# A change to a kernel

A Trainium2 kernel in raw Bass. Each change is traced through the code before it is run; then its result is given, and at the end why.

## The inputs

From the reference program:

~~~python
D_MODEL = 1024
BATCH = 1
SEQ = 2048
DEPTH = 1
EPS = 1e-6
GLA_HEADS = 4
GLA_DK = 48
GLA_DV = 96
GLA_QK_WIDTH = GLA_HEADS * GLA_DK
GLA_WIDTH = GLA_HEADS * GLA_DV
GLA_RANK = 16
GLA_GATE_NORM = 16.0
GLA_CHUNK = 64
FOX_HEADS = 6
FOX_DH = 64
FOX_WIDTH = FOX_HEADS * FOX_DH
FOX_BLOCK = 128
MEM_LEN = 256
MEM_HEADS = 4
MEM_DH = 64
MEM_WIDTH = MEM_HEADS * MEM_DH
MIX_WIDTH = GLA_WIDTH + FOX_WIDTH + MEM_WIDTH
IN_SPLITS = (GLA_QK_WIDTH, GLA_QK_WIDTH, GLA_WIDTH, GLA_RANK, GLA_WIDTH,
             FOX_WIDTH, FOX_WIDTH, FOX_WIDTH, FOX_HEADS, FOX_WIDTH,
             MEM_WIDTH, MEM_WIDTH)
IN_COLS = sum(IN_SPLITS)
kernel_name = "hymba_gla_fox_memory_block"
_drawn_inputs = setup_inputs
def setup_inputs(seed: int = 0) -> dict:
    key = jax.random.key(seed)
    ks = jax.random.split(key, 14)
    f32 = jnp.float32
    nrm = lambda k, s: jax.random.normal(k, s, f32)
    return {
        "x": nrm(ks[0], (BATCH, SEQ, D_MODEL)),
        "mem": nrm(ks[1], (BATCH, MEM_LEN, D_MODEL)),
        "norm_g": 1.0 + 0.02 * nrm(ks[2], (DEPTH, D_MODEL)),
        "w_in": nrm(ks[3], (DEPTH, D_MODEL, IN_COLS)) * D_MODEL ** -0.5,
        "w_alpha_up": nrm(ks[4], (DEPTH, GLA_RANK, GLA_QK_WIDTH)) * GLA_RANK ** -0.5,
        "b_alpha": 0.1 * nrm(ks[5], (DEPTH, GLA_QK_WIDTH)),
        "b_forget": 2.0 + 0.5 * nrm(ks[6], (DEPTH, FOX_HEADS)),
        "gla_norm_g": 1.0 + 0.02 * nrm(ks[7], (DEPTH, GLA_DV)),
        "mem_norm_g": 1.0 + 0.02 * nrm(ks[8], (DEPTH, D_MODEL)),
        "w_mem_kv": nrm(ks[9], (DEPTH, D_MODEL, 2 * MEM_WIDTH)) * D_MODEL ** -0.5,
        "w_out": nrm(ks[10], (DEPTH, MIX_WIDTH, D_MODEL)) * MIX_WIDTH ** -0.5,
        "final_norm_g": 1.0 + 0.02 * nrm(ks[11], (D_MODEL,)),
    }
def setup_inputs(seed=0):
    import zlib
    import numpy as np
    out = dict(_drawn_inputs(seed))
    spreads = {}
    factors = {'norm_g': 3.728,
     'b_alpha': 3.483,
     'gla_norm_g': 8.0,
     'mem_norm_g': 8.0,
     'final_norm_g': 2.829}
    for name, (base, spread) in spreads.items():
        noise = np.random.default_rng([zlib.crc32(name.encode()), seed]).standard_normal(out[name].shape)
        drawn = base * np.exp(spread * noise) if base else spread * noise
        out[name] = __import__('jax').numpy.asarray(drawn.astype(out[name].dtype))
    for name, factor in factors.items():
        out[name] = (out[name] * factor).astype(out[name].dtype)
    return out
~~~

## The kernel

This version passes the check below. Parts that the changes do not touch are left out, as marked.

~~~python
import concourse.bass as bass
from concourse import mybir
from contextlib import ExitStack
F32 = mybir.dt.float32
F32R = mybir.dt.float32r
BF16 = mybir.dt.bfloat16
ALU = mybir.AluOpType
ACT = mybir.ActivationFunctionType
AX = mybir.AxisListType
P = 128
D = 1024
T = 2048
M = 256
KT = D // P
TT = T // P
EPS = 1e-6
CH = 512
NCH = T // CH
GLA_H, GLA_DK, GLA_DV, GLA_R, GLA_C, GLA_GATE = 4, 48, 96, 16, 64, 16.0
FOX_H, DH = 6, 64
MEM_H = 4
MIX_T = 8
TOK_C = FOX_H * DH + FOX_H + GLA_R
FGLR = FOX_H + GLA_R
NSPLIT, NGATE, NRAW = 8, 8, 6
# ... lines 26 to 29 left out
HI, LO = 0, 1
PASSES = [(HI, HI), (HI, LO), (LO, HI)]
class Scratch:
    def __init__(self, nc):
        def dram(name, shape, dt):
            return nc.dram_tensor(name, shape, dt).ap()
        self.split = dram("scr_split", [NSPLIT, 2, P, T], F32)
        self.gates = dram("scr_gates", [NGATE, P, T], F32)
        self.raw = dram("scr_raw", [NRAW * P, T], F32)
        self.fox_v = dram("scr_fox_v", [FOX_H, P, TT, 2 * DH], F32)
        self.mem_k = dram("scr_mem_k", [2, 2, P, M], F32)
        self.mem_v = dram("scr_mem_v", [MEM_H, P, 2, 2 * DH], F32)
        self.lr = dram("scr_lr", [GLA_R, T], F32)
        self.gla_b = dram("scr_gla_b", [64 + GLA_DK, 2, T], F32)
        self.crow = dram("scr_crow", [4, FOX_H, T], F32)
        self.mix = dram("scr_mix", [TT, P, MIX_T, P], F32)
class Pools:
    def __init__(self, nc, ctx, tag, clears=False, cleared=None):
        self.nc, self.ctx, self.tag = nc, ctx, tag
        self.cleared = [] if clears else cleared
        if clears:
            ctx.callback(self.clear)
# ... lines 52 to 54 left out
    def sb(self, name, shape, dt=F32, side="left"):
        return self.ctx.enter_context(self.nc.sbuf_tensor(f"{self.tag}_{name}", shape, dt, side=side))
    def ps(self, name, shape, dt=F32):
        return self.ctx.enter_context(self.nc.psum_tensor(f"{self.tag}_{name}", shape, dt))
    def sem(self, name):
        if self.cleared is None:
            return self.ctx.enter_context(self.nc.semaphore(f"{self.tag}_{name}"))
        sem = self.nc.alloc_semaphore(f"{self.tag}_{name}")
# ... lines 63 to 66 left out
    def __init__(self, nc, ctx):
        k = Pools(nc, ctx, "all")
        self.ident = k.sb("ident", [P, P])
        self.ident_b = k.sb("ident_b", [P, P], BF16)
        self.fox_mask = k.sb("fox_mask", [P, P], BF16)
        self.gla_mask = k.sb("gla_mask", [P, 4, P])
        self.made = k.sem("made")
    def make(self, pool):
        made, fox_mask, gla_mask = self.made, self.fox_mask, self.gla_mask
# ... lines 76 to 91 left out
    ident = consts.ident
# ... lines 93 to 96 left out
    ctx = ExitStack()
# ... lines 98 to 105 left out
        tps = [k.ps(f"tps{i}", [P, 4, P]) for i in range(2)] + tokens.tps
        kps, vps = k.ps("kps", [P, MT, M]), tokens.vps
        x_loaded0, x_loaded1, g_loaded, w_loaded0, w_loaded1, filled, squared, mean_done, rstd_done, normed = map(
            k.sem, "x_loaded0 x_loaded1 g_loaded w_loaded0 w_loaded1 filled squared mean_done rstd_done normed".split())
        transposed, hi_done, lo_done, w_hi, w_lo, k_done, ev_hi, ev_lo, stored = map(
            k.sem, "transposed hi_done lo_done w_hi w_lo k_done ev_hi ev_lo stored".split())
        x_loaded, w_loaded = (x_loaded0, x_loaded1), (w_loaded0, w_loaded1)
# ... lines 113 to 118 left out
            def _(sp):
                for t in range(MT):
                    sp.dma_start(x[:, t, :], mem[0, t * P:(t + 1) * P, :]).then_inc(x_loaded[t], 16)
                sp.dma_start(g[:, :], mem_norm_g[0].partition_broadcast(P)).then_inc(g_loaded, 16)
                for n in range(2):
                    ks = slice(half_k * n, half_k * (n + 1))
                    sp.dma_start(w[:, ks, :], w_mem_kv[0].rearrange("(k p) n -> p k n", p=P)[:, ks, :]
                                 ).then_inc(w_loaded[n], 16)
                tokens.first_loads(sp)
                sp.wait_ge(ev_lo, 1)
                for i in range(MT):
                    for part in (HI, LO):
                        sp.dma_start(scr.mem_k[i, part], kst[part][:, i, :].bitcast(F32)).then_inc(stored, 16)
                sp.wait_ge(stored, 16 * 2 * MT)
# ... lines 133 to 187 left out
            def _(pool):
                consts.make(pool)
                pool.memset(half[:, :], -0.5).then_inc(filled, 1)
                pool.memset(tokens.half[:, :], -0.5).then_inc(filled, 1)
                pool.wait_ge(filled, 2)
                pool.wait_ge(mean_done, 1)
                nc.gpsimd.tensor_tensor(rstd[:, :], ms[:, :], half[:, :], ALU.pow).then_inc(rstd_done, 1)
                for kk in range(tokens.EARLY):
                    tokens.split_weights(pool, kk)
                    if kk == 1:
                        tokens.scale(pool, 0)
                    if kk == 2:
                        tokens.rstds(pool, 0)
                        tokens.rstds(pool, 1)
# ... lines 202 to 233 left out
        self.nc, self.scr, self.ident, self.norm_g, self.w_tok = nc, scr, ident, norm_g, w_tok
        self.x_t, self.x_cols = x[0].rearrange("(t p) d -> t p d", p=P), x_cols
        k, r = Pools(nc, ctx, "tok"), Pools(nc, ctx_steps, "tok")
        self.g = r.sb("g", [P, KT], side="right")
        self.xin = opening.raw_weights
        self.ssq, self.mean, self.rstd = (r.sb(n, [P, TT], side="right") for n in ("ssq", "mean", "rstd"))
        self.half = r.sb("half", [P, 1], side="right")
        self.w_raw = [r.sb(f"wraw{s}", [P, TOK_C], side="right") for s in range(self.RAW)]
        self.w = [r.sb(f"w{i}", [P, KT, TOK_C], F32R, side="right") for i in (HI, LO)]
        base = nc.sbuf_base
        self.slot = [[k.sb(f"slot{s}{i}", [P, KT, P], F32R) for i in (HI, LO)] for s in range(2)]
        self.xT = [nc.alloc_sbuf_tensor_at(f"tok_xT{b}", [P, KT, P], F32, offset=base + 4 * D * b) for b in range(self.XT)]
        self.tps = [k.ps(f"tps{c}", [P, 4, P]) for c in range(2)]
        self.cols_loaded = [k.sem(f"cols_loaded{s}") for s in range(2)]
        self.v_stored = [k.sem(f"v_stored{s}") for s in range(2)]
        self.w_col_hi, self.w_col_lo, self.projected = k.sem("w_col_hi"), k.sem("w_col_lo"), k.sem("projected")
# ... lines 250 to 253 left out
        self.junk = k.ps("junk", [P, 2 * CH])
# ... lines 255 to 257 left out
        self.x_loaded = [k.sem(f"x_loaded{s}") for s in range(2)]
        self.xT_loaded = [k.sem(f"xT_loaded{b}") for b in range(self.XT)]
        self.w_loaded = [k.sem(f"w_loaded{s}") for s in range(self.RAW)]
# ... lines 261 to 264 left out
    def parts(self, t):
        return [slice(kk, kk + 2) for kk in range(0, KT, 2)] if t == 0 else [slice(0, KT)]
    def parts_before(self, t):
        return sum(len(self.parts(i)) for i in range(t))
# ... lines 269 to 275 left out
        for kk in range(KT):
# ... lines 277 to 335 left out
def project_tokens(nc, scr, tk, hT, fglr, w_cols):
    V = FOX_H * DH
    slot, w = tk.slot, tk.w
    ctx = ExitStack()
    with ctx:
# ... lines 341 to 349 left out
        with nc.Block() as block:
# ... lines 351 to 374 left out
            def _(act):
                tk.high_part(nc.scalar, hT, 0)
                for t in range(MT):
                    values, parts = memory_values(t)
                    act.wait_ge(tk.memory_values, t + 1)
                    nc.scalar.activation(parts[:, :, HI, :], values, ACT.Copy).then_inc(tk.memory_hi, 1)
                tk.squares(nc.scalar, 2)
                for t in range(TT + 1):
                    if t:
                        act.wait_ge(multiplied, t)
                        act.wait_ge(v_stored[(t - 1) % 2], 16 * ((t - 1) // 2 + 1))
                        nc.scalar.activation(vst[(t - 1) % 2][:, :, HI, :], heads(t - 1), ACT.Copy).then_inc(v_hi, 1)
                    if t + 1 < TT:
                        tk.high_part(nc.scalar, hT, t + 1)
                    if t + 3 < TT:
                        tk.squares(nc.scalar, t + 3)
# ... lines 391 to 412 left out
            def _(pool):
                tk.split_weights(nc.gpsimd, tk.EARLY)
                tk.scale(nc.gpsimd, 1)
                for kk in range(tk.EARLY + 1, KT):
                    tk.split_weights(nc.gpsimd, kk)
                tk.rstds(nc.gpsimd, 2)
                for t in range(TT):
                    if t + 2 < TT:
                        tk.scale(nc.gpsimd, t + 2)
                    if t + 3 < TT:
                        tk.rstds(nc.gpsimd, t + 3)
                pool.wait_ge(tk.lo_done, tk.parts_before(TT - 2))
                pool.wait_ge(tk.cols_loaded[0], 16)
                nc.gpsimd.tensor_scalar(slot[0][HI][:, :, :], tk.raw_column(0), 1.0, 1.0, ALU.mult, ALU.mult
                                        ).then_inc(tk.w_col_hi, 1)
                pool.wait_ge(tk.w_col_hi, 1)
                nc.gpsimd.tensor_tensor(slot[0][LO][:, :, :], tk.raw_column(0), slot[0][HI][:, :, :].bitcast(F32),
                                        ALU.subtract).then_inc(tk.w_col_lo, 1)
            @block.tensor
            def _(pe):
# ... lines 433 to 478 left out
def columns_and_linear_attention(nc, scr, ident, gla_mask, opening, tk, hT, fglr, w_cols, b_forget, w_alpha_up, b_alpha,
# ... lines 480 to 494 left out
    QT, MB = CH // P, M // P
    MSCALE = DH ** -0.5
    turns = [(2 * r + e, g) for r in range(MEM_H // 2) for g in range(NCH) for e in range(2)]
    ctx = ExitStack()
    with ctx:
        k = Pools(nc, ctx, "cg")
        w_raw = [tk.raw_column(s) for s in range(2)]
# ... lines 502 to 511 left out
        with rows_ctx:
            kr = Pools(nc, rows_ctx, "rows")
            rT, a_full = kr.sb("rT", [FGLR, T]), kr.sb("a", [FOX_H, T])
            parts = [kr.sb(f"part{i}", [FOX_H, T], F32R) for i in (HI, LO)]
# ... lines 516 to 534 left out
            on, mx = kg.sb("on", [P, GV]), [kg.sb(f"mx{s}", [P, 3, P]) for s in range(2)]
# ... lines 536 to 540 left out
        prob = [k.sb(f"prob{s}", [P, QT, M]) for s in range(2)]
# ... lines 542 to 546 left out
        sps, mtps, mops = ([k.ps(f"{n}{s}", [P, CH]) for s in range(2)] for n in ("sps", "mtps", "mops"))
        w_hi, w_lo, projected, v_stored = tk.w_col_hi, tk.w_col_lo, tk.projected, tk.v_stored
# ... lines 549 to 572 left out
        cols_loaded, stored, m_stored = tk.cols_loaded, opening.stored, opening.memory_stored
# ... lines 574 to 577 left out
        raw = scr.raw.rearrange("(j p) t -> j p t", p=P)
        with nc.Block() as block:
            @block.sync
            def _(sp):
                def load_inputs(n):
                    s, cols = n % 2, slice(n * P, (n + 1) * P)
# ... lines 584 to 602 left out
                def load_gate(n):
                    if n >= 2:
                        sp.wait_ge(mixed, n - 1)
                    if n % NCH == 0:
                        last = NCH * (NRAW + 2) + n // NCH
# ... lines 608 to 613 left out
                def store_unit(u):
                    j, c = divmod(u, NCH)
                    cols, s = slice(c * CH, (c + 1) * CH), u % 2
# ... lines 617 to 754 left out
            def _(pe):
# ... lines 756 to 904 left out
            def _(act):
# ... lines 906 to 935 left out
                def squares(n):
# ... lines 937 to 940 left out
                    for h in range(GLA_H):
                        cols = slice(h * GLA_DV, (h + 1) * GLA_DV)
# ... lines 943 to 969 left out
                def memory_exponentials(t):
# ... lines 971 to 974 left out
                    for i in range(QT):
# ... lines 976 to 979 left out
                        nc.scalar.activation(prob[t % 2][:, i, :], sps[i // 2][:, (i % 2) * M:(i % 2 + 1) * M], ACT.Exp,
                                             bias=nm[t % 2][:, i:i + 1], scale=MSCALE,
                                             accum_out=rsum[t % 2][:, i:i + 1]).then_inc(m_expd, 1)
# ... lines 983 to 1014 left out
            def _(dve):
# ... lines 1016 to 1058 left out
                def mask(n):
# ... lines 1060 to 1072 left out
                def advance_states(n):
# ... lines 1074 to 1077 left out
                    for e in range(2):
                        m = 2 * n + e
                        for p in range(PAIRS):
                            if m:
                                dve.wait_ge(state_done, 2 * PAIRS * (m - 1) + 2 * p + 2)
                            for h in range(2):
                                rows = slice(HB * h, HB * h + GLA_DK)
                                cols = slice(h * GLA_DV, (h + 1) * GLA_DV)
# ... lines 1086 to 1090 left out
                def gated(n):
# ... lines 1092 to 1185 left out
            def _(pool):
# ... lines 1187 to 1320 left out
class Ring:
    def __init__(self, it, per):
        self.it, self.per = it, per
    def at(self, n):
        return self.it * self.per + n
class Opening:
    TILES = ("qa", "qb", "ka", "kb", "v")
    LOADS = 9
    def __init__(self, nc, ctx):
        k = Pools(nc, ctx, "open")
        base = nc.sbuf_base
        self.tile = k.sb("tile", [P, len(self.TILES), CH], F32R)
        self.zeroed, self.filled, self.loaded = k.sem("zeroed"), k.sem("filled"), k.sem("loaded")
        self.raw_weights = [nc.alloc_sbuf_tensor_at(f"open_raw{s}", [P, D], F32, offset=base + 4 * D * s) for s in range(2)]
        self.stored, self.memory_stored = [k.sem(f"stored{s}") for s in range(2)], k.sem("memory_stored")
# ... lines 1336 to 1339 left out
class Head:
    def __init__(self, nc, ctx, scr, e, opening=None):
        self.scr, self.e, self.opening = scr, e, opening
        k = Pools(nc, ctx, f"fox{e}")
        self.n0 = 0 if opening is None else 1
        self.base = nc.sbuf_base
        self.tiles = {n: k.sb(n, [P, T - CH * self.n0], F32R) for n in ("qa", "qb", "ka", "kb")}
        self.v = k.sb("v", [P, TT - 4 * self.n0, 2 * DH], F32R)
        self.zeroed, self.filled = k.sem("zeroed"), k.sem("filled")
        self.values_loaded = None if opening is None else k.sem("values_loaded")
        self.loaded = [k.sem("loaded")] if opening is None else (
            [opening.loaded] + [k.sem(f"loaded{g}") for g in range(1, NCH)])
    def cols(self, name, c0, n=1):
# ... lines 1353 to 1361 left out
    def fill(self, eng, c0, n):
        zeroed, filled, before = self.zeroed, self.filled, c0 - self.n0
# ... lines 1364 to 1384 left out
    def load_sums(self, eng, r, piece, c0, n=1):
        head, cols = bass.ds(2 * r + self.e, 1), slice(c0 * CH, (c0 + n) * CH)
# ... lines 1387 to 1390 left out
    def load_values(self, eng, r, piece, c0, n=1):
        done = self.values_loaded if self.opening is not None and piece == 1 else self.loaded[piece]
        src = self.scr.fox_v[bass.ds(2 * r + self.e, 1), :, 4 * c0:4 * (c0 + n), :].rearrange("a p b c -> (a p) b c")
        eng.dma_start(self.values(c0, n).bitcast(F32), src).then_inc(done, 16)
    def load_qk(self, eng, r, piece, c0, n=1):
        self.load_queries(eng, r, piece, c0, n)
# ... lines 1397 to 1403 stand in the diff
    QT = CH // P
    PT = 4
    DEPTH = PT - 1
# ... lines 1407 to 1413 left out
    turns = [(0, g) for g in range(NG)] + [(1, g) for g in reversed(range(NG))]
    keys_of = lambda g: CH * (g + 1)
    ctx = ExitStack()
    with ctx:
# ... lines 1418 to 1423 stand in the diff
        nm = [k.sb(f"nm{b}", [P, CH // P]) for b in range(2)]
        rsum = [k.sb(f"rsum{b}", [P, CH // P]) for b in range(2)]
        rinv = [k.sb(f"rinv{b}", [P, CH // P]) for b in range(2)]
        ones = k.sb("ones", [P, P], F32R)
        rparts = [[k.sb(f"rpart{b}{i}", [P, CH // P], F32R) for i in (HI, LO)] for b in range(2)]
        diag = [[k.sb(f"diag{b}{i}", [P, CH // P, P], F32R) for i in (HI, LO)] for b in range(2)]
# ... lines 1430 to 1437 stand in the diff
                 "weighed inverted ones_made rinv_hi rinv_lo diag_done spread low_done added scaled gated sp_goes").split()
        (pool_goes, gate_scaled, gate_loaded0, gate_loaded1, scored, negated, maxed, expd, transposed, pt_hi, pt_lo,
         weighed, inverted, ones_made, rinv_hi, rinv_lo, diag_done, spread, low_done, added, scaled, gated,
         sp_goes) = map(k.sem, names)
        gate_loaded, stored = (gate_loaded0, gate_loaded1), weights_out.heads_stored
# ... lines 1443 to 1448 stand in the diff
            return (sum(len(list(score_units(*x))) for x in turns[:t]),
                    sum(len(list(key_units(*x))) for x in turns[:t]))
        def plan(t, last):
            units = list(key_units(*turns[t]))
            ahead = [] if last and t + 1 == n_turns else list(score_units(*turns[(t + 1) % n_turns]))
# ... lines 1454 to 1465 left out
        with nc.Block() as block:
            @block.sync
            def _(sp):
# ... lines 1469 to 1478 left out
                for g in range(2, NCH):
# ... lines 1480 to 1482 left out
                    sp.wait_ge(first.filled, 2 * g)
# ... lines 1484 to 1486 left out
                sp.wait_ge(second.filled, 2)
                second.load_qk(sp, 0, 0, 0, NCH)
                second.load_values(sp, 0, 0, 0, NCH)
                weights_out.first_loads(sp)
                for s in range(2):
                    sp.wait_ge(opening.stored[s], ColumnUnits.sent_before(ColumnUnits.UNITS + s))
# ... lines 1493 to 1505 stand in the diff
                        sp.dma_start(dst.rearrange("a p b t -> p a (b t)"),
                                     om[t % 2].rearrange("p (a t) -> p a t", t=P)).then_inc(stored[t % 2], 16)
                        if t + 2 < n_turns:
                            load_gate(r, t + 2)
                        elif not last:
                            load_gate(r + 1, t + 2 - n_turns)
                        if not last and t + 2 in (n_turns // 2, n_turns):
                            sp.wait_ge(scored, r * n_scores + at_turn(t + 2)[0])
# ... lines 1514 to 1517 left out
                            else:
                                second.load_qk(sp, r + 1, 0, 0, NCH)
                        if not last and t + 1 in (n_turns // 2, n_turns):
                            if e == 0:
                                for g in range(NCH):
                                    first.load_values(sp, r + 1, g, g)
# ... lines 1524 to 1529 stand in the diff
                    S, K, G, E = Ring(r, n_scores), Ring(r, n_keys), Ring(r, n_turns), Ring(r, QT * n_turns)
                    def scores(u, n):
                        e, g, i, c, w = u
                        if i == QT - 1 and c == 0 and e == 0:
                            pe.wait_ge(first.loaded[g], (r + 1 + n // n_scores) * 16 * (Opening.LOADS - (g == 1)))
                        if n == n_scores // 2:
                            pe.wait_ge(second.loaded[0], (r + 1) * 16 * Opening.LOADS)
                        if n >= 2:
                            pe.wait_ge(negated, S.at(n - 1))
# ... lines 1539 to 1597 left out
                    for x in waiting:
                        weigh(*x)
# ... lines 1600 to 1605 stand in the diff
                    S, K, G = Ring(r, n_scores), Ring(r, n_keys), Ring(r, n_turns)
                    M = Ring(r, maxima_before(n_turns))
                    def exponentials(t, i):
                        w = keys_of(turns[t % n_turns][1]) - (CH - P * (i + 1))
                        if turns[t % n_turns][1] == 0:
                            act.wait_ge(negated, S.at(at_turn(t)[0] + QT - i))
                        else:
                            act.wait_ge(maxed, M.at(maxima_before(t) + QT - i))
                        nc.scalar.activation(prob[t % 2][:, i, 0:w], prob[t % 2][:, i, 0:w], ACT.Exp,
                                             bias=nm[t % 2][:, i:i + 1], scale=-1.0,
                                             accum_out=rsum[t % 2][:, i:i + 1]).then_inc(expd, 1)
                    def pt_high(u, n):
                        e, g, j, i0 = u
                        act.wait_ge(transposed, K.at(n + 1))
                        act.wait_ge(weighed, K.at(max(n - PT + 1, 0)))
# ... lines 1621 to 1630 stand in the diff
                    if prologue:
                        for i in reversed(range(QT)):
                            exponentials(0, i)
                        return
                    for t in range(n_turns):
# ... lines 1636 to 1643 left out
                first.load_high(act, 0, 1, 1)
                act.wait_ge(first.filled, 2)
                first.load_sums(act, 0, 1, 1)
                round_(0, False, prologue=True)
                for s in range(2):
# ... lines 1649 to 1654 stand in the diff
                    S, K, G, E = Ring(r, n_scores), Ring(r, n_keys), Ring(r, n_turns), Ring(r, QT * n_turns)
                    def negate(u, n, t):
                        e, g, i, c, w = u
                        dve.wait_ge(scored, S.at(n + 1))
                        if t >= 1 and i == QT - 1 and c == 0:
                            dve.wait_ge(transposed, K.at(at_turn(t - 1)[1]))
                        nc.vector.tensor_scalar(prob[t % 2][:, i, c * CH:c * CH + w], sps[n % 2][:, 0:w], -SCALE, None,
                                                ALU.mult, ALU.min,
                                                accum_out=nmax[t % 2][:, i, c:c + 1] if g else nm[t % 2][:, i:i + 1]
                                                ).then_inc(negated, 1)
                        if c == g and g:
                            dve.wait_ge(negated, S.at(n + 1))
# ... lines 1667 to 1678 left out
                    def add(t):
                        dve.wait_ge(low_done, G.at(t + 1))
                        dve.wait_ge(gated, G.at(max(t - 1, 0)))
                        nc.vector.tensor_tensor(o[t % 2], ops[t % 2][DH * (t % 2):DH * (t % 2 + 1), :], low[t % 2], ALU.add
                                                ).then_inc(added, 1)
# ... lines 1684 to 1687 left out
                    for t in range(n_turns):
                        k0, s1 = at_turn(t)[1], at_turn(t + 1)[0]
                        ahead, steps = plan(t, last)
                        for m, (u, made, _) in enumerate(steps):
                            for a in made:
                                negate(ahead[a], s1 + a, t + 1)
                            pt_low(u, k0 + m)
                            if m == 0:
# ... lines 1696 to 1704 stand in the diff
                    first.fill(pool, g, 1)
                second.fill(pool, 0, NCH)
                pool.wait_ge(first.filled, 2 * (NCH - 1))
                pool.wait_ge(second.filled, 2)
                pool.memset(ones[:, :].bitcast(F32), 1.0).then_inc(ones_made, 1)
                pool.wait_ge(ones_made, 1)
                def round_(r, last):
                    G = Ring(r, n_turns)
                    def diagonals(t):
                        parts, sums = rparts[t % 2], rinv[t % 2]
                        pool.wait_ge(inverted, G.at(t + 1))
                        pool.wait_ge(spread, G.at(max(t - 1, 0)))
                        pool.wait_ge(gated, G.at(max(t - 1, 0)))
                        pool.sem_inc(pool_goes, 1)
                        nc.gpsimd.tensor_copy(parts[HI][:, :], sums[:, :]).then_inc(rinv_hi, 1)
# ... lines 1720 to 1730 left out
                        pool.wait_ge(diag_done, G.at(t + 1))
                        pool.sem_inc(pool_goes, 1)
                    def gated_output(t):
                        b = t % 2
                        pool.wait_ge(gate_loaded[b], 16 * (r * (n_turns // 2) + t // 2 + 1))
                        pool.wait_ge(scaled, G.at(t + 1))
                        nc.gpsimd.tensor_tensor(gate[b], scale[b], gate[b], ALU.mult
                                                ).then_inc(gate_scaled, 1)
                        pool.wait_ge(gate_scaled, G.at(t + 1))
                        pool.wait_ge(added, G.at(t + 1))
                        pool.wait_ge(stored[b], 16 * (r * (n_turns // 2) + t // 2))
                        pool.sem_inc(pool_goes, 1)
# ... lines 1743 to 1753 stand in the diff
    def __init__(self, nc, ctx, scr, w_out, final_norm_g):
        self.nc, self.scr, self.w_out, self.final_norm_g = nc, scr, w_out, final_norm_g
        k = Pools(nc, ctx, "outw")
        self.g = k.sb("g", [P, D])
        self.raw = [k.sb(f"raw{s}", [P, D]) for s in range(self.OWN)]
        self.mix_raw = [k.sb(f"mix{s}", [P, MIX_T, P]) for s in range(2)]
        self.loaded, self.g_loaded = [k.sem(f"loaded{kk}") for kk in range(MIX_T)], k.sem("g_loaded")
        self.mix_loaded = [k.sem(f"mix_loaded{s}") for s in range(2)]
        self.heads_stored = [k.sem(f"heads_stored{s}") for s in range(2)]
# ... lines 1763 to 1765 left out
    def load(self, sp, kk):
        sp.dma_start(self.raw[kk][:, :], self.w_out[0, kk * P:(kk + 1) * P, :]).then_inc(self.loaded[kk], 16)
    def load_mix(self, sp, n):
        sp.dma_start(self.mix_raw[n % 2][:, :, :], self.scr.mix[self.ORDER[n]]).then_inc(self.mix_loaded[n % 2], 16)
    def first_loads(self, sp):
        for kk in range(self.OWN):
# ... lines 1772 to 1903 stand in the diff
    ctx = ExitStack()
    with ctx:
        consts = Constants(nc, ctx)
        ident, ident_b, fox_mask, gla_mask = consts.ident, consts.ident_b, consts.fox_mask, consts.gla_mask
        opening = Opening(nc, ctx)
        h_ctx = ExitStack()
        with h_ctx:
            steps_ctx = ExitStack()
            with steps_ctx:
# ... lines 1913 to 1916 left out
                fglr = kh.sb("fglr", [P, TT, FGLR])
                project_tokens(nc, scr, tokens, hT, fglr, w_cols)
            columns_and_linear_attention(nc, scr, ident, gla_mask, opening, tokens, hT, fglr, w_cols, b_forget,
                                         w_alpha_up, b_alpha, gla_norm_g)
# ... lines 1921 to 1928 stand in the diff
    a = {n: np.ascontiguousarray(inputs[n]) for n in (
        "x", "mem", "norm_g", "w_alpha_up", "b_alpha", "b_forget", "gla_norm_g", "mem_norm_g", "w_mem_kv",
        "w_out", "final_norm_g")}
    a["x_cols"] = np.ascontiguousarray(a["x"][0].reshape(TT, P, KT, P).transpose(0, 3, 2, 1))
# ... lines 1933 to 1941 left out
def kernel(**inputs):
# ... lines 1943 to 1950 left out
    shape, dtype = _OUTS[0]
# ... lines 1952 to 1955 left out
~~~

## The check

Each version is built for the chip and then run in the instruction-level simulator with its race detector on. The run must end, and the outputs must be finite and agree with the reference within bounds. A version can fail by a data race, a semaphore race, a deadlock, NaN or inf, wrong values, a read of memory that it has not written, or a refusal by the build. The simulator fills memory that was never written with NaN and refuses most reads of bytes that still belong to an earlier tile.

## Change 1, to the kernel above

~~~diff
--- before.py
+++ after.py
@@ -1397,7 +1397,7 @@
         self.load_keys(eng, r, piece, c0, n)
         self.load_high(eng, r, piece, c0, n)
         self.load_sums(eng, r, piece, c0, n)
-def forgetting_attention(nc, scr, ident, ident_b, mask, opening, first, weights_out):
+def forgetting_and_output(nc, scr, ident, ident_b, mask, opening, first, weights_out, out, x):
     NG = T // CH
     ROUNDS = FOX_H // 2
     SCALE = DH ** -0.5
@@ -1418,6 +1418,7 @@
         k = Pools(nc, ctx, "fox")
         second = Head(nc, ctx, scr, 1)
         heads = (first, second)
+        prob_base = nc.sbuf_base
         prob = [k.sb(f"prob{b}", [P, QT, T]) for b in range(2)]
         pT = [[k.sb(f"pT{b}{i}", [P, CH], F32R) for i in (HI, LO)] for b in range(PT)]
         nmax = [k.sb(f"nmax{b}", [P, CH // P, 4]) for b in range(2)]
@@ -1430,8 +1431,8 @@
         gate_t, low_t, scale_t, o_t, om_t = (k.sb(n, [P, CH]) for n in "gate low scale o om".split())
         gate, low, scale, o, om = ([x[DH * b:DH * (b + 1), :] for b in range(2)]
                                    for x in (gate_t, low_t, scale_t, o_t, om_t))
-        sps = [k.ps(f"sps{b}", [P, CH]) for b in range(2)]
-        tps = [k.ps(f"tps{b}", [P, CH]) for b in range(3)]
+        score_banks, unit_banks = k.ps("sps", [P, 2, CH]), k.ps("tps", [P, 3, CH])
+        sps, tps = [score_banks[:, b, :] for b in range(2)], [unit_banks[:, b, :] for b in range(3)]
         ops = [k.ps(f"ops{b}", [P, CH]) for b in range(2)]
         rps = k.ps("rps", [P, CH])
         names = ("pool_goes gate_scaled gate_loaded0 gate_loaded1 scored negated maxed expd transposed pt_hi pt_lo "
@@ -1443,6 +1444,8 @@
         n_scores = sum(len(list(score_units(*t))) for t in turns)
         n_keys = sum(len(list(key_units(*t))) for t in turns)
         n_turns = len(turns)
+        output = OutProjection(nc, ctx, out, x, weights_out, 8 * ROUNDS * n_turns, first, second, prob_base,
+                               (score_banks[:, :, :], unit_banks[:, 0:2, :]))
         def maxima_before(t):
             return sum(QT * (g > 0) for _, g in turns[:t])
         def at_turn(t):
@@ -1493,13 +1496,18 @@
                 sp.wait_ge(opening.memory_stored, 8 * ColumnUnits.TURNS)
                 def round_(r, last):
                     for t, (e, g) in enumerate(turns):
-                        if last and t == NG + 2:
+                        if last and t == NG:
+                            for kk in range(weights_out.OWN, MIX_T):
+                                weights_out.load(sp, kk)
+                        if last and t == NG + 1:
                             for b in range(2):
                                 sp.wait_ge(stored[b], 16 * (r * (n_turns // 2) + (NG + 2 - b) // 2))
                             weights_out.load_mix(sp, 0)
                             weights_out.load_mix(sp, 1)
-                            for kk in range(weights_out.OWN, MIX_T):
-                                weights_out.load(sp, kk)
+                        if last and t == n_turns - 1:
+                            sp.wait_ge(scored, ROUNDS * n_scores)
+                            output.load_x(sp, 0)
+                            output.load_x(sp, 1)
                         sp.wait_ge(gated, r * n_turns + t + 1)
                         sp.sem_inc(sp_goes, 1)
                         dst = scr.mix[4 * g:4 * g + 4, DH * e:DH * (e + 1), bass.ds(r + 3, 1), :]
@@ -1524,6 +1532,7 @@
                             else:
                                 second.load_values(sp, r + 1, 0, 0, NCH)
                 rounds(round_)
+                output.sync(sp)
             @block.tensor
             def _(pe):
                 def round_(r, last, prologue=False):
@@ -1600,6 +1609,8 @@
                     spread_sums(n_turns - 1)
                 round_(0, False, prologue=True)
                 rounds(round_)
+                pe.wait_ge(negated, ROUNDS * n_scores)
+                output.tensor(pe)
             @block.scalar
             def _(act):
                 def round_(r, last, prologue=False):
@@ -1621,10 +1632,14 @@
                         nc.scalar.activation(pT[n % PT][HI][:, i0 * P:CH], tps[n % 3][:, i0 * P:CH], ACT.Copy
                                              ).then_inc(pt_hi, 1)
                     def low_half(t):
+                        if last and t == n_turns - 1:
+                            output.weight_high(act, 0)
                         act.wait_ge(weighed, K.at(at_turn(t + 1)[1]))
                         act.wait_ge(added, G.at(t))
                         nc.scalar.activation(low[t % 2], ops[t % 2][DH * (1 - t % 2):DH * (2 - t % 2), :], ACT.Copy
                                              ).then_inc(low_done, 1)
+                        if last and t == n_turns - 1:
+                            output.weight_high(act, 1)
                         act.wait_ge(spread, G.at(t + 1))
                         act.wait_ge(gated, G.at(max(t - 1, 0)))
                         nc.scalar.activation(scale[t % 2], rps[DH * (t % 2):DH * (t % 2 + 1), :], ACT.Copy).then_inc(scaled, 1)
@@ -1649,6 +1664,7 @@
                     act.wait_ge(opening.stored[s], ColumnUnits.sent_before(ColumnUnits.UNITS + s))
                 act.wait_ge(opening.memory_stored, 8 * ColumnUnits.TURNS)
                 rounds(round_)
+                output.scalar(act)
             @block.vector
             def _(dve):
                 def round_(r, last, prologue=False):
@@ -1696,9 +1712,13 @@
                                 invert(t)
                             if ends(t, m):
                                 add(t - 1)
+                    if last:
+                        output.mix_low(dve, 0)
+                        output.weight_low(dve, 0)
                     add(n_turns - 1)
                 round_(0, False, prologue=True)
                 rounds(round_)
+                output.vector(dve)
             @block.gpsimd
             def _(pool):
                 for g in range(1, NCH):
@@ -1743,11 +1763,14 @@
                         nc.gpsimd.tensor_tensor(om[b], o[b], gate[b], ALU.mult).then_inc(gated, 1)
                     for t in range(n_turns):
                         diagonals(t)
+                        if last and t == n_turns - 2:
+                            output.mix_high(pool, 0)
+                            pool.wait_ge(output.mix_hi, 1)
                         if t:
                             gated_output(t - 1)
                     gated_output(n_turns - 1)
                 rounds(round_)
-    return 8 * ROUNDS * n_turns
+                output.gpsimd(pool)
 class OutWeights:
     OWN = 3
     ORDER = [4 * g + a for g in reversed(range(NCH)) for a in range(TT // NCH)]
@@ -1772,132 +1795,132 @@
             self.load(sp, kk)
         sp.dma_start(self.g[:, :], self.final_norm_g.rearrange("(a d) -> a d", a=1)[0].partition_broadcast(P)
                      ).then_inc(self.g_loaded, 16)
-def project_out(nc, out, x, weights, head_stores):
-    x_t = x[0].rearrange("(t p) d -> t p d", p=P)
-    out_t = out[0].rearrange("(t p) d -> t p d", p=P)
-    NC = D // CH
-    ORDER, w_raw, mix_raw, g = weights.ORDER, weights.raw, weights.mix_raw, weights.g
+class OutProjection:
     LAST = TT - 1
-    ctx = ExitStack()
-    with ctx:
+    def __init__(self, nc, ctx, out, x, weights, head_stores, first, second, prob, banks):
+        self.nc, self.weights, self.head_stores = nc, weights, head_stores
+        self.x_t = x[0].rearrange("(t p) d -> t p d", p=P)
+        self.out_t = out[0].rearrange("(t p) d -> t p d", p=P)
         k = Pools(nc, ctx, "out")
-        w = [k.sb(f"w{i}", [P, MIX_T, D], F32R) for i in (HI, LO)]
-        mix = [[k.sb(f"mix{s}{i}", [P, MIX_T, P], F32R) for i in (HI, LO)] for s in range(2)]
-        xin, y, o = ([k.sb(f"{n}{s}", [P, D]) for s in range(2)] for n in ("x", "y", "o"))
-        junk = k.sb("junk", [P, D])
-        st = k.sb("st", [P, 5])
-        yps = [k.ps(f"yps{s}", [P, NC, CH]) for s in range(2)]
+        row = 4 * D
+        at = lambda name, shape, offset, dt=F32: nc.alloc_sbuf_tensor_at(f"out_{name}", shape, dt, offset=offset)
+        self.w = [at(f"w{i}", [P, MIX_T, D], prob + MIX_T * row * i, F32R) for i in (HI, LO)]
+        mix_at = (first.base + row * (MIX_T - weights.OWN), second.base)
+        self.mix = [[at(f"mix{s}{i}", [P, MIX_T, P], mix_at[s] + row * i, F32R) for i in (HI, LO)] for s in range(2)]
+        self.xin = [at(f"x{s}", [P, D], second.base + row * (4 + s)) for s in range(2)]
+        self.y = [at(f"y{s}", [P, D], second.base + row * (6 + s)) for s in range(2)]
+        self.junk = at("junk", [P, D], second.base + row * 9)
+        self.o = [at(f"o{s}", [P, D], second.base + row * (2 + s)) for s in range(2)]
+        self.st = k.sb("st", [P, 5])
+        self.yps = banks
         names = ("w_hi w_lo mix_hi mix_lo x_loaded0 x_loaded1 projected added "
                  "squared summed mean_done filled rstd_done normed stored0 stored1").split()
-        (w_hi, w_lo, mix_hi, mix_lo, x_loaded0, x_loaded1, projected, added,
-         squared, summed, mean_done, filled, rstd_done, normed, stored0, stored1) = map(k.sem, names)
-        w_loaded, mix_loaded = weights.loaded, weights.mix_loaded
-        x_loaded, stored = (x_loaded0, x_loaded1), (stored0, stored1)
-        def parts(n):
-            return [slice(CH * c, CH * (c + 1)) for c in range(NC)] if n == LAST else [slice(0, D)]
-        with nc.Block() as block:
-            @block.sync
-            def _(sp):
-                def load_x(n):
-                    sp.dma_start(xin[n % 2][:, :], x_t[ORDER[n]]).then_inc(x_loaded[n % 2], 16)
-                load_x(0)
-                load_x(1)
-                for s in range(2):
-                    sp.wait_ge(weights.heads_stored[s], head_stores)
-                for n in range(2, TT):
-                    sp.wait_ge(mix_lo, n - 1)
-                    weights.load_mix(sp, n)
-                    sp.wait_ge(added, n - 1)
-                    load_x(n)
-            @block.tensor
-            def _(pe):
-                for t in range(TT):
-                    if t >= 2:
-                        pe.wait_ge(added, t - 1)
-                    if t:
-                        pe.wait_ge(mix_lo, t + 1)
-                    columns = [range(NC)] if t < LAST else [[c] for c in range(NC)]
-                    for group in columns:
-                        for kk in range(MIX_T):
-                            for n, (a, b) in enumerate(PASSES):
-                                if t == 0:
-                                    pe.wait_ge(w_lo if b == LO else w_hi, kk + 1)
-                                    if kk == 0:
-                                        pe.wait_ge(mix_lo if a == LO else mix_hi, 1)
-                                for c in group:
-                                    mm = nc.tensor.matmul(yps[t % 2][:, c, :], mix[t % 2][a][:, kk, :],
-                                                          w[b][:, kk, c * CH:(c + 1) * CH],
-                                                          start=(kk == 0 and n == 0), stop=(kk == MIX_T - 1 and n == 2))
-                        mm.then_inc(projected, 1)
-            @block.vector
-            def _(dve):
-                def mix_low(n):
-                    s = n % 2
-                    dve.wait_ge(mix_hi, n + 1)
-                    nc.vector.tensor_tensor(mix[s][LO][:, :, :], mix_raw[s][:, :, :], mix[s][HI][:, :, :].bitcast(F32),
-                                            ALU.subtract).then_inc(mix_lo, 1)
+        (self.w_hi, self.w_lo, self.mix_hi, self.mix_lo, x_loaded0, x_loaded1, self.projected, self.added, self.squared,
+         self.summed, self.mean_done, self.filled, self.rstd_done, self.normed, stored0, stored1) = map(k.sem, names)
+        self.x_loaded, self.stored = (x_loaded0, x_loaded1), (stored0, stored1)
+    def parts(self, n):
+        return [slice(CH * c, CH * (c + 1)) for c in range(D // CH)] if n == self.LAST else [slice(0, D)]
+    def load_x(self, sp, n):
+        sp.dma_start(self.xin[n % 2][:, :], self.x_t[self.weights.ORDER[n]]).then_inc(self.x_loaded[n % 2], 16)
+    def sync(self, sp):
+        for s in range(2):
+            sp.wait_ge(self.weights.heads_stored[s], self.head_stores)
+        for n in range(2, TT):
+            sp.wait_ge(self.mix_lo, n - 1)
+            self.weights.load_mix(sp, n)
+            sp.wait_ge(self.added, n - 1)
+            self.load_x(sp, n)
+    def tensor(self, pe):
+        nc, w, mix, yps = self.nc, self.w, self.mix, self.yps
+        for t in range(TT):
+            if t >= 2:
+                pe.wait_ge(self.added, t - 1)
+            if t:
+                pe.wait_ge(self.mix_lo, t + 1)
+            columns = [range(D // CH)] if t < self.LAST else [[c] for c in range(D // CH)]
+            for group in columns:
                 for kk in range(MIX_T):
-                    dve.wait_ge(w_hi, kk + 1)
-                    nc.vector.tensor_tensor(w[LO][:, kk, :], w_raw[kk][:, :], w[HI][:, kk, :].bitcast(F32),
-                                            ALU.subtract).then_inc(w_lo, 1)
-                    if kk in (0, MIX_T - 1):
-                        mix_low(min(kk, 1))
-                dve.wait_ge(weights.g_loaded, 16)
-                for n in range(TT):
-                    s = n % 2
-                    dve.wait_ge(x_loaded[s], 16 * (n // 2 + 1))
-                    for i, cols in enumerate(parts(n)):
-                        dve.wait_ge(projected, n + i + 1)
-                        nc.vector.tensor_tensor(y[s][:, cols], yps[s][:, :, :].rearrange("p c n -> p (c n)")[:, cols],
-                                                xin[s][:, cols], ALU.add).then_inc(added, 1)
-                    dve.wait_ge(squared, n + len(parts(n)))
-                    if n == LAST:
-                        nc.vector.tensor_tensor(st[:, 0:1], st[:, 0:1], st[:, 4:5], ALU.add).then_inc(summed, 1)
-                        dve.wait_ge(summed, 1)
-                    nc.vector.tensor_scalar(st[:, 1:2], st[:, 0:1], 1.0 / D, EPS, ALU.mult, ALU.add
-                                            ).then_inc(mean_done, 1)
-                    dve.wait_ge(rstd_done, n + 1)
-                    if n >= 2:
-                        dve.wait_ge(stored[s], 16 * (n // 2))
-                    for cols in parts(n):
-                        nc.vector.scalar_tensor_tensor(o[s][:, cols], y[s][:, cols], st[:, 3:4], g[:, cols], ALU.mult,
-                                                       ALU.mult).then_inc(normed, 1)
-                    if n + 2 < TT:
-                        mix_low(n + 2)
-            @block.gpsimd
-            def _(pool):
-                def mix_high(n):
-                    s = n % 2
-                    pool.wait_ge(mix_loaded[s], 16 * (n // 2 + 1))
-                    if n >= 2:
-                        pool.wait_ge(projected, n - 1)
-                    nc.gpsimd.tensor_scalar(mix[s][HI][:, :, :], mix_raw[s][:, :, :], 1.0, 1.0, ALU.mult, ALU.mult
-                                            ).then_inc(mix_hi, 1)
-                mix_high(0)
-                mix_high(1)
-                pool.memset(st[:, 2:3], -0.5).then_inc(filled, 1)
-                pool.wait_ge(filled, 1)
-                for n in range(TT):
-                    pool.wait_ge(mean_done, n + 1)
-                    nc.gpsimd.tensor_tensor(st[:, 3:4], st[:, 1:2], st[:, 2:3], ALU.pow).then_inc(rstd_done, 1)
-                    if n + 2 < TT:
-                        mix_high(n + 2)
-            @block.scalar
-            def _(act):
-                for kk in range(MIX_T):
-                    act.wait_ge(w_loaded[kk], 16)
-                    nc.scalar.activation(w[HI][:, kk, :], w_raw[kk][:, :], ACT.Copy).then_inc(w_hi, 1)
-                for n in range(TT):
-                    s = n % 2
-                    for i, cols in enumerate(parts(n)):
-                        act.wait_ge(added, n + i + 1)
-                        nc.scalar.activation(junk[:, cols], y[s][:, cols], ACT.Square, accum_out=st[:, 4 * i:4 * i + 1]
-                                             ).then_inc(squared, 1)
-                    for i, cols in enumerate(parts(n)):
-                        act.wait_ge(normed, n + i + 1)
-                        act.dma_start(out_t[ORDER[n]][:, cols], o[s][:, cols]).then_inc(stored[s], 16)
-                act.wait_ge(stored[0], 16 * (TT // 2))
-                act.wait_ge(stored[1], 16 * (TT // 2 + 1))
+                    for n, (a, b) in enumerate(PASSES):
+                        if t == 0:
+                            pe.wait_ge(self.w_lo if b == LO else self.w_hi, kk + 1)
+                            if kk == 0:
+                                pe.wait_ge(self.mix_lo if a == LO else self.mix_hi, 1)
+                        for c in group:
+                            mm = nc.tensor.matmul(yps[t % 2][:, c, :], mix[t % 2][a][:, kk, :],
+                                                  w[b][:, kk, c * CH:(c + 1) * CH],
+                                                  start=(kk == 0 and n == 0), stop=(kk == MIX_T - 1 and n == 2))
+                mm.then_inc(self.projected, 1)
+    def weight_low(self, dve, kk):
+        dve.wait_ge(self.w_hi, kk + 1)
+        self.nc.vector.tensor_tensor(self.w[LO][:, kk, :], self.weights.raw[kk][:, :], self.w[HI][:, kk, :].bitcast(F32),
+                                     ALU.subtract).then_inc(self.w_lo, 1)
+    def mix_low(self, dve, n):
+        s = n % 2
+        dve.wait_ge(self.mix_hi, n + 1)
+        self.nc.vector.tensor_tensor(self.mix[s][LO][:, :, :], self.weights.mix_raw[s][:, :, :],
+                                     self.mix[s][HI][:, :, :].bitcast(F32), ALU.subtract).then_inc(self.mix_lo, 1)
+    def vector(self, dve):
+        nc, st, y, o, yps, xin, g = self.nc, self.st, self.y, self.o, self.yps, self.xin, self.weights.g
+        for kk in range(1, MIX_T):
+            self.weight_low(dve, kk)
+        self.mix_low(dve, 1)
+        dve.wait_ge(self.weights.g_loaded, 16)
+        for n in range(TT):
+            s = n % 2
+            dve.wait_ge(self.x_loaded[s], 16 * (n // 2 + 1))
+            for i, cols in enumerate(self.parts(n)):
+                dve.wait_ge(self.projected, n + i + 1)
+                nc.vector.tensor_tensor(y[s][:, cols], yps[s].rearrange("p c n -> p (c n)")[:, cols],
+                                        xin[s][:, cols], ALU.add).then_inc(self.added, 1)
+            dve.wait_ge(self.squared, n + len(self.parts(n)))
+            if n == self.LAST:
+                nc.vector.tensor_tensor(st[:, 0:1], st[:, 0:1], st[:, 4:5], ALU.add).then_inc(self.summed, 1)
+                dve.wait_ge(self.summed, 1)
+            nc.vector.tensor_scalar(st[:, 1:2], st[:, 0:1], 1.0 / D, EPS, ALU.mult, ALU.add
+                                    ).then_inc(self.mean_done, 1)
+            dve.wait_ge(self.rstd_done, n + 1)
+            if n >= 2:
+                dve.wait_ge(self.stored[s], 16 * (n // 2))
+            for cols in self.parts(n):
+                nc.vector.scalar_tensor_tensor(o[s][:, cols], y[s][:, cols], st[:, 3:4], g[:, cols], ALU.mult,
+                                               ALU.mult).then_inc(self.normed, 1)
+            if n + 2 < TT:
+                self.mix_low(dve, n + 2)
+    def mix_high(self, pool, n):
+        s = n % 2
+        pool.wait_ge(self.weights.mix_loaded[s], 16 * (n // 2 + 1))
+        if n >= 2:
+            pool.wait_ge(self.projected, n - 1)
+        self.nc.gpsimd.tensor_scalar(self.mix[s][HI][:, :, :], self.weights.mix_raw[s][:, :, :], 1.0, 1.0, ALU.mult, ALU.mult
+                                     ).then_inc(self.mix_hi, 1)
+    def gpsimd(self, pool):
+        nc, st = self.nc, self.st
+        self.mix_high(pool, 1)
+        pool.memset(st[:, 2:3], -0.5).then_inc(self.filled, 1)
+        pool.wait_ge(self.filled, 1)
+        for n in range(TT):
+            pool.wait_ge(self.mean_done, n + 1)
+            nc.gpsimd.tensor_tensor(st[:, 3:4], st[:, 1:2], st[:, 2:3], ALU.pow).then_inc(self.rstd_done, 1)
+            if n + 2 < TT:
+                self.mix_high(pool, n + 2)
+    def weight_high(self, act, kk):
+        act.wait_ge(self.weights.loaded[kk], 16)
+        self.nc.scalar.activation(self.w[HI][:, kk, :], self.weights.raw[kk][:, :], ACT.Copy).then_inc(self.w_hi, 1)
+    def scalar(self, act):
+        nc, st, y, o = self.nc, self.st, self.y, self.o
+        for kk in range(2, MIX_T):
+            self.weight_high(act, kk)
+        for n in range(TT):
+            s = n % 2
+            for i, cols in enumerate(self.parts(n)):
+                act.wait_ge(self.added, n + i + 1)
+                nc.scalar.activation(self.junk[:, cols], y[s][:, cols], ACT.Square, accum_out=st[:, 4 * i:4 * i + 1]
+                                     ).then_inc(self.squared, 1)
+            for i, cols in enumerate(self.parts(n)):
+                act.wait_ge(self.normed, n + i + 1)
+                act.dma_start(self.out_t[self.weights.ORDER[n]][:, cols], o[s][:, cols]).then_inc(self.stored[s], 16)
+        act.wait_ge(self.stored[0], 16 * (TT // 2))
+        act.wait_ge(self.stored[1], 16 * (TT // 2 + 1))
 def hymba_block(nc, out, x, x_cols, mem, norm_g, w_cols, w_tok, w_alpha_up, b_alpha, b_forget, gla_norm_g, mem_norm_g,
                 w_mem_kv, w_out, final_norm_g):
     scr = Scratch(nc)
@@ -1921,8 +1944,7 @@
         weights_out = OutWeights(nc, ctx, scr, w_out, final_norm_g)
         head = Head(nc, ctx, scr, 0, opening)
         weights_out.use(head)
-        head_stores = forgetting_attention(nc, scr, ident, ident_b, fox_mask, opening, head, weights_out)
-        project_out(nc, out, x, weights_out, head_stores)
+        forgetting_and_output(nc, scr, ident, ident_b, fox_mask, opening, head, weights_out, out, x)
 _OUTS = [((1, T, D), "float32")]
 def laid_out(inputs):
     import numpy as np
~~~

### Trace

1. The hunks in order.
- The function is renamed and takes `out, x`.
- `prob_base = nc.sbuf_base` is recorded just before `prob` is allocated.
- `sps` and `tps` become slices of `score_banks` [P,2,CH] and `unit_banks` [P,3,CH].
- `OutProjection` is built with `head_stores = 8*3*8 = 192` and `yps = (score_banks, unit_banks[:, 0:2, :])`.
- SP, last round: weight loads 3..7 at t=4, `load_mix` 0 and 1 at t=5 (was t=6), `load_x` 0 and 1 at t=7 after `scored`.
- Each engine appends its output part after `rounds`; PE first waits on `negated`.
- ACT `low_half(7)`: `weight_high` 0 and 1.
- DVE: `mix_low(0)` and `weight_low(0)` before `add(7)`.
- POOL: `mix_high(0)` at t=6.
- `project_out` becomes a class: `w` aliases `prob`; `mix`, `xin`, `y`, `o`, `junk` alias head tiles; 16 semaphores.
- The caller drops `project_out`, and the block boundary between the two phases goes with it.

2. Layout, row = 4096 bytes. `prob[b]` is 4·2048·4 = 32 KiB, so `w[HI]` covers `prob[0]` and `w[LO]` covers `prob[1]`; row kk/2 of `prob` holds `w[:, kk]`. Head `second` has qa rows 0-1, qb 2-3, ka 4-5, kb 6-7, v 8-9. So `mix[1]` lies on qa, `o` on qb, `xin` on ka, `y` on kb, `junk` (row 9) on the upper half of v. Head `first` has four tiles of 6 KiB and v of 12·128·4 = 6 KiB, 30 KiB in all. `mix[0]` sits at rows 5 and 6, bytes 20480 to 28672, inside it. `raw[3..7]` are appended in `use`, which is left out; five rows, 0-4, would fit below `mix[0]`. PSUM stays at 2+3+2+1 = 8 banks, each matmul output one bank.

3. Turns: t=0..3 are (0,0)..(0,3), t=4..7 are (1,3),(1,2),(1,1),(1,0). In the last round r=2.

4. Weight loads at t=4. Do they overwrite head-0 tiles still read? In iteration 3 SP waited `gated >= r*8+4`, which follows `added` for turn 3, hence turn 3's scores and weighing. Head 0 is finished; the loads are ordered.

5. `load_mix` moved to t=5. The wait is `stored[b] >= 16*(r*4 + (NG+2-b)//2)`, with the constant unchanged. For b=0: (6)//2 = 3, so 16·(8+3) = 176, stores of turns 0, 2, 4. For b=1: 5//2 = 2, so 160, turns 1, 3. Is any of these issued later on SP, a deadlock? At the top of t=5 turns 0..4 are issued, so both counts arrive. `ORDER[0], ORDER[1]` are tiles 12 and 13 (g=3), written by turns 3 and 4, both covered. Tiles n≥2 load after `heads_stored >= 192`, which equals 16·12 per semaphore.

6. `load_x` at t=7 writes ka of `second` after `scored >= ROUNDS*n_scores`, the last score matmul. Can PE reach that without SP's later work? Turn 7's scores are made ahead during turn 6, and the gate for turn 7 was loaded in iteration 5. No cycle appears here.

7. POOL `mix_high(0)` at t=6 waits `mix_loaded[0] >= 16`. SP issues that at the top of t=5, after `gated >= r*8+5` in iteration 4. POOL issues `gated_output(4)` in its iteration 5, before t=6, so the wait is met. The write lands on head-0 kb and v bytes, last read in turn 3; `diagonals(6)` waited `gated >= G.at(5)`, which follows that.

8. ACT `weight_high(0)` writes `prob[0]` bytes 0..4095, row i=0, columns 0..1023. `prob[0]` serves turn 6, and PE's transposes read it. ACT's `pt_high` waits `transposed >= K.at(n+1)` for each unit, so all turn-6 transposes are complete once ACT has passed turn 6's last `pt_high`. The placement of `low_half(7)` is in lines 1636-1643, left out; it waits for `weighed` through turn 7, which needs ACT's own `pt_high` of turn 7 earlier, so it stands after them. ACT's own Exp writes precede those transposes. `weight_high` 1..7 are covered the same way.

9. DVE `weight_low(0)` writes `prob[1]`, read by turn 7's transposes. It waits `w_hi >= 1`, and by step 8 ACT had seen `transposed` through turn 7. DVE's `pt_low` calls for turn 7 also stand before it. Cycle check: ACT waits `added >= G.at(7)` after `weight_high(0)`; that is `add(6)`, issued inside the loop before `mix_low(0)`. `mix_low(0)` needs POOL's t=6 step, which needs `inverted` for turn 6 only. `add(7)` then needs `low_done`, free of `w_lo`.

10. PSUM `yps[0]` on `sps`: last read by `negate`; PE waits `negated >= ROUNDS*n_scores`. `yps[1]` on `tps[0..1]`: read by `pt_high` and `pt_low`. PE at t=1 waits `mix_lo >= 2`, issued on DVE after all `pt_low`, and has seen `w_hi` from ACT after all `pt_high`; the last `weigh` also needs both parts. Each group opens with `start=True` at kk=0, n=0, per bank, which the Trainium skill, PSUM — Partial Sum Buffer, requires so stale bits from transposes are cleared. DVE alone reads `yps`; reuse at t≥2 waits `added >= t-1`.

11. `mix_high(1)` writes qa of `second`, read by score matmuls. POOL's last `gated_output(7)` waits `added >= G.at(8)`, which follows weighing, exponentials and scores of turn 7. It also waits `mix_loaded[1]`.

12. `y` on kb and `o` on qb: DVE writes after `projected >= 1`, past all scores. `junk` on v: ACT writes after output `added >= 1`, which follows `projected`, later than the last `weigh`; ACT also waited `weighed` in `low_half(7)`.

13. Counts in the moved body. `w_hi` rises 0,1 in `low_half`, then 2..7; `w_lo` 0, then 1..7; `mix_hi` 0, 1, then n+2; `mix_lo` likewise. The waits `kk+1` and `n+1` match. At n=15 two parts give `projected` 16 and 17, `stored[1]` = 16·9. `st[:, 2:3]` is set before its first read.

14. Build. The `last and` branches are Python conditions as in the existing SP code; `rounds` is left out. The 16 output semaphores now coexist with the 23 attention ones and the heads'; the Trainium skill, Trainium Architecture — The Big Picture, gives 256 per core, and the printed live set is far under that. Earlier phases' reservations cannot be summed. SBUF grows only by `st`.

15. No fault follows from the printed lines. The riskiest new access is `weight_low(0)` writing over `prob[1]` during turn 7, closed by `dve.wait_ge(self.w_hi, kk + 1)` behind ACT's `act.wait_ge(transposed, K.at(n + 1))`. Residual risk lies in the unseen placement of `low_half` and of `raw[3..7]`. The forecast is a pass.

Verdict before the run: it passes the check (chance of passing: 66 in 100).

### Result

The version failed with a data race.

~~~text
RaceCondition: Serialization hazard (Pool instruction with Q7 core 0 reading SBUF partitions 64-79 then Pool instruction with Q7 core 4 reading SBUF partitions 64-79): the earlier instruction is Pool instruction #481 and engine Pool is only synchronized with Pool instructions through #480 when the current instruction issues; two Q7 cores both reading, or both writing, the same 16 SBUF partitions at the same time can corrupt data and hang the Pool engine (seen on trn2 hardware). Make the Pool engine wait for the earlier instruction's completion before it issues the current one.
Earlier instruction:
I-15188 :  PL TensorTensor out=[dt.float32@fox_om_set+32768:[[512, 64], [1, 512]]] in=[dt.float32@fox_o_set+32768:[[512, 64], [1, 512]], dt.float32@fox_gate_set+32768:[[512, 64], [1, 512]]] op=AluOpType.mult  update:S[fox_gated]++1
Current instruction:
I-15190 :  PL TensorScalarPtr wait:S[outw_mix_loaded1]>=16 out=[dt.float32r@out_mix10_7814_set:[[1024, 128], [1, 1024]]] in=[dt.float32@outw_mix1_set:[[1024, 128], [1, 1024]], 1, 1] op0=AluOpType.mult reverse0=False op1=AluOpType.mult reverse1=False apply_transpose=False is_tensor_scalar_addr=False is_scalar_tensor_tensor=False is_tensor_tensor_scan=False negate_second_output=False  update:S[out_mix_hi]++1
~~~

## Trying a fix

The message pairs Pool's last `gated_output(7)` multiply (I-15188, #481, 64 partitions) with `mix_high(1)` (I-15190, 128 partitions). With b = 1 the multiply starts at partition 64. Pool counts Q7 cores from the operand's start, so core 0 takes partitions 64-79; in `mix_high(1)` core 4 takes them. `output.gpsimd(pool)` puts the two back to back. Between them Pool waits only for `mix_loaded[1]`, which says nothing about #481; the wait on `added` precedes #481. The old block boundary between attention and projection is gone. Pool must wait for the last `gated`: 3 rounds of 8 turns make `ROUNDS * n_turns` = 24. Before the call, one wait covers everything after it. `mix_high(0)` needs no further wait: `diagonals(6)` waited for turn 4's `gated`, and `mix_hi` is waited before `gated_output(5)`.

~~~diff
--- before.py
+++ after.py
@@ -1771,4 +1771,5 @@
                     gated_output(n_turns - 1)
                 rounds(round_)
+                pool.wait_ge(gated, ROUNDS * n_turns)
                 output.gpsimd(pool)
 class OutWeights:
~~~

The wait for 24 is met only when #481 has completed, so cores 0 and 4 no longer share partitions 64-79. `gated` rises once per turn, and SP's last wait already asks for 24, so the count is reachable. The last multiply depends on nothing that Pool does later, so no cycle arises. The remaining risk is a hidden second fault: the overlay of `raw[3..7]` and `mix[0]` on the first head, or the placement of `low_half(7)`. Chance of passing: 82 in 100.

The patched version passed the check.

The run confirms that one wait on `gated` removes the message and that no second fault was hidden behind it; the patched version was not run on a chip. The patch cures the fault. Cores 0 and 4 still both serve partitions 64-79, one in each instruction, but no longer at the same time. The patch gives up only the overlap of that multiply with the start of `mix_high(1)`. The printed lines show no other place to mend.

## Why change 1 failed

Two Q7 cores that read, or write, the same 16 partitions must be ordered, even when the tensors differ. The rule comes from the message; the Trainium skill, GPSIMD Engine Reference, agrees that consecutive Pool instructions do not hold the cores in step. Before the change a separate `nc.Block` likely ordered the pair. Chip harm rests on the message ("seen on trn2 hardware"); this kernel on a chip is not run.

The trace in hindsight. Step 11 visited the right instruction and asked one question: "`mix_high(1)` writes qa of `second`, read by score matmuls". It closed that overwrite correctly, but that question is about bytes, and the two POOL instructions share none. It never compared their partition ranges.

Step 1 noted "the block boundary between the two phases goes with it", and no step listed what that boundary had ordered on POOL.

The printed code showed the pattern. The change itself adds `pool.wait_ge(output.mix_hi, 1)` after `mix_high(pool, 0)`, a wait of POOL on its own instruction before `gated_output(5)` on partitions 64-127; step 7 passed over it. `diagonals` likewise waits on `gated` before its first copy, and a wait on `diag_done` stands before `gated_output`. The join after `rounds(round_)` had no such wait.

Step 15's "No fault follows from the printed lines" is false. It also put the residual risk in the unseen placement of `low_half` and `raw[3..7]`, while the fault lay at a printed join; the patched version passed with both untouched. Step 7 is wrong in a detail that changes nothing: row 5 ends at byte 24576, where v of head `first` begins, so `mix_high(0)` writes kb alone and only `mix_low(0)` reaches v. The counts in steps 2, 5, 13 and 14 recount correctly.

To carry over. When a block boundary is removed or a compute instruction is added to the GPSIMD queue, compare the start partition and partition range of each instruction after the join, or of the added one, with those of every earlier GPSIMD compute instruction that may still be running, and those of the added one also with the instructions that follow it and may issue before it has completed. Where ranges that both read, or both write, overlap but start at different partitions, look for an explicit drain between them, or for a wait that is met only after the earlier instruction has completed, on its own semaphore or on one raised after it, even if the two share no tensor.
